# A change to a kernel

A Trainium2 kernel in raw Bass. Each change is traced through the code before it is run; then its result is given, and at the end why.

## The inputs

From the reference program:

~~~python
D_MODEL = 1024
BATCH = 1
SEQ = 512
DEPTH = 1
DEC_BATCH = 8
DEC_SEQ = 1
PAST_LEN = 2048
PAGE_SIZE = 128
D_MIX = 2 * D_MODEL
D_ATTN = D_MIX // 2
D_SSM = D_MIX - D_ATTN
MLA_HEADS = 8
QK_NOPE = 128
QK_ROPE = 64
V_HEAD = D_ATTN // MLA_HEADS
Q_RANK = 384
KV_RANK = 256
ROPE_THETA = 10000.0
SOFTMAX_SCALE = (QK_NOPE + QK_ROPE) ** -0.5
SSD_HEADDIM = 64
SSD_HEADS = D_SSM // SSD_HEADDIM
SSD_GROUPS = 2
HEADS_PER_GROUP = SSD_HEADS // SSD_GROUPS
D_STATE = 128
CONV_W = 4
CONV_DIM = D_SSM + 2 * SSD_GROUPS * D_STATE
CHUNK = 128
Q_BLOCK = 128
EPS = 1e-6
NEG_BIG = -1e30
SPLIT_POINTS = (Q_RANK,
                Q_RANK + KV_RANK,
                Q_RANK + KV_RANK + QK_ROPE,
                Q_RANK + KV_RANK + QK_ROPE + D_ATTN,
                Q_RANK + KV_RANK + QK_ROPE + D_ATTN + D_SSM,
                Q_RANK + KV_RANK + QK_ROPE + D_ATTN + D_SSM + CONV_DIM)
D_IN_PROJ = SPLIT_POINTS[-1] + SSD_HEADS
kernel_name = 'hymba_mla_ssd_decode_step'
~~~

The reference program's inputs, by name, type and shape:

~~~text
x_prompt: float32 [1, 512, 1024]
x_sample: float32 [8, 1, 1024]
cache_ckv: float32 [1, 160, 128, 256]
cache_krope: float32 [1, 160, 128, 64]
state_conv: float32 [1, 8, 3, 1536]
state_ssm: float32 [1, 8, 16, 64, 128]
page_table: int32 [8, 16]
norm_pre: float32 [1, 1024]
w_in: float32 [1, 1024, 4304]
q_a_norm: float32 [1, 384]
w_q_b: float32 [1, 384, 1536]
kv_a_norm: float32 [1, 256]
w_uk: float32 [1, 256, 8, 128]
w_uv: float32 [1, 256, 8, 128]
conv_w: float32 [1, 4, 1536]
conv_b: float32 [1, 1536]
dt_bias: float32 [1, 16]
a_log: float32 [1, 16]
d_skip: float32 [1, 16]
ssm_norm: float32 [1, 1024]
w_out: float32 [1, 2048, 1024]
norm_post: float32 [1, 1024]
~~~

## The kernel

This version passes the check below. Parts that the changes do not touch are left out, as marked.

~~~python
import concourse.bass as bass
from concourse import mybir
from contextlib import ExitStack
F = mybir.dt.float32
R = mybir.dt.float32r
I32 = mybir.dt.int32
ALU = mybir.AluOpType
ACT = mybir.ActivationFunctionType
AX = mybir.AxisListType
P = 128
D = 1024
NT, NB = 512, 8
TT = NT + NB
HALF = TT // 2
KD = D // P
H, NOPE, ROPE, VH = 8, 128, 64, 128
QR, KVR = 384, 256
SH, HD, GR, NS = 16, 64, 2, 128
CH, NCH = 128, 4
XT = 12
# ... lines 21 to 23 left out
SCALE = (NOPE + ROPE) ** -0.5
EPS = 1e-6
NEG = -1e30
# ... lines 27 to 34 stand in the diff
    UNIT0.append(_u)
# ... lines 36 to 41 stand in the diff
VSLOT = [divmod(min(16 * 19 + 32 * (n + 1) // 3 + 10, 16 * NIN - 1), 16) for n in range(NSTEP - 1)]
C_PRE, C_QA, C_KV, C_CW, C_CB, C_D, C_SN, C_PN = 0, 8, 11, 13, 61, 73, 81, 89
NCOL = 97
M_ID, M_ONE, M_TRI, M_MQ, M_ML = range(5)
T_E0, T_E1, T_RQ, T_RK = range(4)
NORM_TILES = [8, 3, 2, 4, 4, 16]
NORM_WIDTH = [D, QR, KVR, 512, 512, D]
SQ0 = [sum(NORM_TILES[:i]) for i in range(7)]
SUMS = [3, 2, 1, 0, 0, 12]
SUM0 = [sum(SUMS[:i]) for i in range(7)]
INV0 = [0, 2, 4, 6, 6, 6]
SHARE = 5
LAST = ((0, 4), (4, 7), (7, 8))
NOUT = 16
# ... lines 56 to 68 stand in the diff
for _i, _it in enumerate(ITEMS[:NIN]):
    if _it[0] == "in" and TILES[_it[1]][0] in "zx":
        (ZT if TILES[_it[1]][0] == "z" else XI)[TILES[_it[1]][1]] = _i
TB = TT * 4
A_, B_, C_, D_, K_ = 0, 16 * TB, 32 * TB, 44 * TB, 56 * TB
F_ = K_ + 4 * TB
G_ = F_ + 24576
H_ = G_ + 36864
def build(nc, a):
# ... lines 78 to 81 left out
    def sem(name):
        return ctx.enter_context(nc.semaphore(name))
# ... lines 84 to 105 left out
    xbc = at("xbc", [P, XT, TT], F, C_)
# ... lines 107 to 116 left out
    outp = at("outp", [P, 8, TT], F, D_ + 8 * TB)
# ... lines 118 to 120 left out
    w_hi = [at(f"w_hi{s}", [P, 1024], R, F_ + 8192 + 4096 * s) for s in range(2)]
    w_lo = [at(f"w_lo{s}", [P, 1024], R, F_ + 16384 + 4096 * s) for s in range(2)]
# ... lines 123 to 140 left out
    r_pre = at("r_pre", [P, TT], F, H_)
    xres_u = at("xres_u", [P, TT], F, H_ + TB)
    u = [at("u0", [P, TT], F, H_ + TB), at("u1", [P, TT], F, H_ + 2 * TB)]
    sq = [at("sq0", [P, TT], F, H_ + 3 * TB), at("sq1", [P, TT], F, H_ + 4 * TB)]
    xdte = [at("xdte0", [P, 512], F, H_ + 3 * TB), at("xdte1", [P, 512], F, H_ + 4 * TB)]
    sqs = at("sqs", [P, TT], F, H_ + 5 * TB)
# ... lines 147 to 151 left out
    for name, shape in (("cm", [P, 5, P]), ("cols", [P, NCOL]), ("rows", [P, 2, SH]), ("qlp", [P, 2, NB, 32]),
# ... lines 153 to 167 left out
        if name == "olT":
            gacc = at("gacc", [P, NT], F, o)
        if name == "qrl":
            orow = at("orow", [P, 2 * P], F, o)
        if name == "qru":
# ... lines 173 to 176 left out
            gsum = at("gsum", [P, GR, NB], F, o + 768)
# ... lines 178 to 181 left out
    cm, cols, rows, qlp, qrl, qru = (small[k] for k in ("cm", "cols", "rows", "qlp", "qrl", "qru"))
    ckbc, olT, xlast, dtt, acum, toend, ealast = (small[k] for k in ("ckbc", "olT", "xlast", "dtt", "acum", "toend", "ealast"))
    nmh, alpha, rs, lsum, epsc, nmx, rsum = (small[k] for k in ("nmh", "alpha", "rs", "lsum", "epsc", "nmx", "rsum"))
    ident_r = at("ident_r", [P, P], R, CM_ + 4 * P * M_MQ)
    mask_r = at("mask_r", [P, P], R, CM_ + 4 * P * M_ML)
    def col(c):
        return cols[:, c:c + 1]
    pm = ctx.enter_context(nc.psum_tensor("pm", [P, 4, 512], F))
    px = ctx.enter_context(nc.psum_tensor("px", [P, 4, 512], F))
# ... lines 191 to 201 left out
    s_dx, s_sts = sem("dx_loaded"), sem("conv_state_loaded")
# ... lines 203 to 207 left out
    a_mask, a_gf, a_out = sem("mask_rounded"), sem("group_factor_done"), sem("out_copied")
# ... lines 209 to 211 left out
    a_xhi, a_whi, a_sq, a_rt = sem("xw_hi_done"), sem("w_hi_done"), sem("squares_done"), sem("roots_done")
    a_qhi, a_dt, a_silu, a_tap = sem("qn_hi_done"), sem("dt_exp_done"), sem("silu_done"), sem("conv_tap_done")
    a_prob, a_ptb, a_zs = sem("sample_prob_done"), sem("ptb_copied"), sem("z_silu_done")
    a_cvs, a_bct, a_cp, a_dx = sem("conv_sample_silu"), sem("bc_t_copied"), sem("b_cb_copied"), sem("dx_exp_done")
# ... lines 216 to 223 left out
    v_cs, v_xdt, v_st, v_dm, v_y = sem("conv_sample_done"), sem("xdt_done"), sem("states_done"), sem("decay_cb_done"), sem("y_done")
    v_dot = sem("sample_dots_done")
# ... lines 226 to 238 left out
    p_bct, p_v, p_os, p_ring = sem("bc_transposed"), sem("v_full"), sem("o_sample_full"), sem("ring_full")
    p_or, a_or = sem("o_sample_rows_full"), sem("o_sample_rows_copied")
    p_s, p_o = sem("s_full"), sem("o_full")
    s_cols, s_rot, s_rows = sem("cols_loaded"), sem("rotations_loaded"), sem("rows_loaded")
    halves = [slice(0, HALF), slice(HALF, TT)]
    def slot(i):
        return i % 2 if i < NIN else (i - NIN + 2) % 4
    def loaded(i):
# ... lines 247 to 252 stand in the diff
        return 1 + RING_AT[use] % 2
    def steps(i, r=None):
        return [n for n, (item, k) in enumerate(SLOT) if item == i and r in (None, k // 8)]
    def sums(i, r):
        return [n for n, (item, k) in enumerate(VSLOT) if item == i and k // 8 == r]
# ... lines 258 to 263 left out
    def _(sp):
        def load_item(i):
            it, s = ITEMS[i], slot(i)
# ... lines 267 to 273 stand in the diff
                sp.wait_ge(v_wlo, i - 1)
            if it[0] == "in":
                sp.dma_start(w_raw[s], a["w_in"][it[1]]).then_inc(s_wl[s], 16)
            elif it[0] == "qb":
# ... lines 278 to 293 left out
        sp.dma_start(cm, a["cm"]).then_inc(s_const, 16)
# ... lines 295 to 325 left out
        def load_ea(t):
            if t >= 2:
                sp.wait_ge(v_y, t - 1)
# ... lines 329 to 331 left out
        def load_uk(h):
            if h >= 2:
                sp.wait_ge(p_ring, RING_AT["k", h - 2] + 1)
            sp.dma_start(w_uk[:, h % 2], a["w_uk"][:, h]).then_inc(s_ukl[h % 2], 16)
        def load_state(b):
            sp.dma_start(hring[b], a["ssm_state"][b]).then_inc(s_hl[b], 16)
        def load_bcs(b):
            if b >= 2:
                sp.wait_ge(v_dot, 8 * (b - 1))
                sp.wait_ge(v_h, 8 * (b - 1))
            sp.dma_start(bcs[b % 2], bc_dram.rearrange("(k b) n -> b k n", b=NB)[b].partition_broadcast(P))\
              .then_inc(s_bcs[b % 2], 16)
        def store_state(b):
            sp.wait_ge(v_h, 8 * b + 8)
            sp.dma_start(a["o_ssms"][b], hring[b]).then_inc(s_hs0 if b < 2 else s_hst, 16)
# ... lines 347 to 379 left out
        load_state(0)
        sp.wait_ge(p_st, 2 * NCH)
        load_state(1)
        sp.wait_ge(s_bcd, 16)
        sp.wait_ge(p_cb, 2)
        load_bcs(0)
        load_bcs(1)
        uk = {1: 4, 2: 5, 3: 6, 4: 7}
        for t in range(5):
            load_acb(2 * t + 6)
            load_acb(2 * t + 7)
            load_ea(t + 2)
            if t in uk:
                load_uk(uk[t])
# ... lines 394 to 416 stand in the diff
                sp.dma_start(xres_u, a["xT"][:, 7]).then_inc(s_xr, 16)
            load_item(i)
            if i in bc_after:
                load_bcs(bc_after[i])
            if i >= NIN + 20:
                store_state(i - NIN - 18)
        def store_out(h, m):
# ... lines 424 to 427 left out
            sp.dma_start(a["o_y"][:, m, halves[h]], outp[:, m, halves[h]]).then_inc(s_out, 16)
        for i in range(NIN + 26, len(ITEMS)):
# ... lines 430 to 432 left out
        for n, (m0, m1) in enumerate(LAST):
            sp.wait_ge(v_fin, SHARE + n + 1)
            sp.dma_start(a["o_y"][:, m0:m1, halves[1]], outp[:, m0:m1, halves[1]]).then_inc(s_out, 16)
# ... lines 436 to 440 left out
    def _(act):
        def hi(i):
            s, n = slot(i), 768 if ITEMS[i][0] == "qb" else 1024
            act.wait_ge(s_wl[s], loaded(i))
            if i >= NIN + 4 and ITEMS[i - 4][3] == 0:
                act.wait_ge(p_half, HALVES[i - 4])
# ... lines 447 to 453 stand in the diff
                act.wait_ge(p_acc, UNIT0[i - 1])
            act.activation(w_hi[s][:, 0:n], w_raw[s][:, 0:n], ACT.Copy).then_inc(a_whi, 1)
        def square(inst, j, src):
            n, width = SQ0[inst] + j, NT if inst in (3, 4) else TT
            if inst == 0:
                act.activation((sqa, sqb)[j // 4][:, j % 4, :], src, ACT.Square).then_inc(a_sq, 1)
                return
            if inst in (3, 4):
                t = n - SQ0[3]
# ... lines 463 to 469 left out
            act.activation(sq[n % 2][:, 0:width], src, ACT.Square).then_inc(a_sq, 1)
        def out_square(j):
            h, m = j // 8, j % 8
            if j == 0:
                act.wait_ge(g_sqg, 6)
            if m >= 2:
# ... lines 476 to 483 stand in the diff
        def root(inst, dst):
            for h in range(2):
                act.wait_ge(p_ss, (2 * inst if inst < 5 else 6) + h + 1)
                act.activation(dst[:, halves[h]], px[:, h, 0:HALF], ACT.Sqrt, bias=epsc, scale=1.0 / NORM_WIDTH[inst])\
                   .then_inc(a_rt, 1)
        def group_log(g, dst):
            act.wait_ge(p_ring, RING_AT["sum", g] + 1)
            act.activation(dst[:, 0:NT], pm[:, bank(("sum", g)), :], ACT.Ln, bias=epsc, scale=1.0 / NORM_WIDTH[3 + g])\
               .then_inc(a_ring, 1)
        def group_factor(g, dst):
            act.wait_ge(a_ring, RING_AT["sum", g] + 1)
            act.activation(dst[:, 0:NT], dst[:, 0:NT], ACT.Exp, scale=-0.5).then_inc(a_gf, 1)
        def tap(t):
# ... lines 497 to 499 left out
            act.activation(u[t % 2][:, 0:NT], xbc[:, t, 0:NT], ACT.Copy, scale=col(C_CW + 4 * t + 3)).then_inc(a_tap, 1)
        def silu_x(t):
            act.wait_ge(v_conv, t + 1)
            act.wait_ge(g_last, t + 1)
            act.activation(xbc[:, t, 0:NT], u[t % 2][:, 0:NT], ACT.Silu, bias=col(C_CB + t)).then_inc(a_silu, 1)
# ... lines 505 to 507 left out
        def copy_ptb(n):
# ... lines 509 to 511 left out
            act.activation(ptb[:, n % 2, :], px[:, 2, 0:P], ACT.Copy).then_inc(a_ptb, 1)
# ... lines 513 to 524 left out
        def x_high(k):
            act.wait_ge(s_x[k // 2], 16)
            act.activation(xw_hi[:, k, :], xraw[:, k, :], ACT.Copy, scale=col(C_PRE + k)).then_inc(a_xhi, 1)
        def first_hi(i):
            act.wait_ge(s_wl[i], 16)
            for part in range(2):
                c = slice(512 * part, 512 * part + 512)
                act.activation(w_hi[i][:, c], w_raw[i][:, c], ACT.Copy).then_inc(a_whi, 1)
# ... lines 533 to 544 left out
        for i in range(NIN):
# ... lines 546 to 562 left out
            if i == 6:
                root(2, r_kv)
                for k in range(3):
                    act.wait_ge(v_qa, k + 1)
                    act.activation(qn_hi[:, k, :], first[:, k, :], ACT.Copy, scale=col(C_QA + k)).then_inc(a_qhi, 1)
# ... lines 568 to 572 left out
            if i == 11:
                act.wait_ge(s_const, 16)
                act.activation(mask_r, cm[:, M_MQ, :], ACT.Copy).then_inc(a_mask, 1)
                act.wait_ge(a_mask, 1)
                act.activation(ident_r, cm[:, M_ID, :], ACT.Copy).then_inc(a_mask, 1)
# ... lines 578 to 593 left out
            if i in (ZT[7] + 1, ZT[11] + 1):
                for t in range(4, 8) if i == ZT[7] + 1 else range(8, 12):
                    silu_z(t)
                if i == ZT[11] + 1:
                    act.wait_ge(v_cs, 1)
                    act.wait_ge(g_last, XT)
                    act.activation(xbc[:, 0:8, NT:TT], cvs[:, 0, 0:8], ACT.Silu).then_inc(a_cvs, 1)
                    act.activation(cvs[:, 1], cvs[:, 0], ACT.Silu).then_inc(a_cvs, 1)
        copy_ptb(NSTEP - 1)
        def decays(h):
            act.wait_ge(s_acb[h % 6], 16 * (h // 6 + 1))
            for c in range(NCH):
                x = dec[h % 6][:, CH * c:CH * c + CH]
                last = act.activation(x, x, ACT.Relu, bias=acum[:, SH * c + h:SH * c + h + 1], scale=-1.0)
            last.then_inc(a_fall, 1)
            act.wait_ge(a_fall, h + 1)
            act.activation(dec[h % 6], dec[h % 6], ACT.Exp, scale=-1.0).then_inc(a_dec, 1)
        def state_decay(n):
            b = n // 2
            act.wait_ge(s_hl[b], 16)
            for t in range(4 * (n % 2), 4 * (n % 2) + 4):
                act.activation(hring[b][:, t, :], hring[b][:, t, :], ACT.Copy, scale=dxs[:, 1, t, b:b + 1]).then_inc(a_h, 1)
        def gated_square(t):
            act.wait_ge(g_gate, t + 1)
            square(3 + t // 4, t % 4, xbc[:, t, 0:NT])
        def exp_ea(t):
            act.wait_ge(s_ea[t % 2], 32 * (t // 2 + 1))
            act.activation(ea[:, t % 2, :], ea[:, t % 2, :], ACT.Exp).then_inc(a_ea, 1)
        def copy_v(n):
            act.wait_ge(p_v, n + 1)
            act.activation(v[:, n % 4, 512 * (n // 4):512 * (n // 4) + 512], pm[:, 2 + n % 2, :], ACT.Copy).then_inc(a_v, 1)
        def copy_k(h):
            act.wait_ge(p_ring, RING_AT["k", h] + 1)
            if h >= 2:
                act.wait_ge(p_s, 4 * (h - 1))
            act.activation(kn[:, h % 2, :], pm[:, bank(("k", h)), :], ACT.Copy).then_inc(a_ring, 1)
        def exps(h, b):
            n_ = 4 * h + b
            act.wait_ge(v_m, n_ + 1)
            if h >= 2:
                act.wait_ge(p_ring, RING_AT["t", h - 2, 3] + 1)
            i0, n, k = poff(b), P * (b + 1), 4 * (h % 2) + b
            act.activation(pr[:, h % 2, i0:i0 + n], px[:, n_ % 3, 0:n], ACT.Exp, bias=nmx[:, k:k + 1], accum_out=rsum[:, k:k + 1])\
               .then_inc(a_p, 1)
        def copy_pt(h, b):
            act.wait_ge(p_ring, RING_AT["t", h, b] + 1)
            if h:
                act.wait_ge(p_o, 4 * h + b - 3)
            act.activation(pt[:, toff(b):toff(b) + 512 - P * b], pm[:, bank(("t", h, b)), 0:512 - P * b], ACT.Copy)\
               .then_inc(a_ring, 1)
        def mix_high(h):
            act.wait_ge(v_mix, h + 1)
            act.activation(mix_hi[:, h, 0:NT], u[h % 2][:, 0:NT], ACT.Copy).then_inc(a_mhi, 1)
        def ssm_high(t):
            act.wait_ge(v_gm, t + 1)
            act.activation(mix_hi[:, 8 + t, 0:NT], xbc[:, t, 0:NT], ACT.Copy).then_inc(a_shi, 1)
        for k in range(2):
            act.wait_ge(p_b, k + 1)
            act.activation(btok[:, 2 * k:2 * k + 2], px[:, k, :].rearrange("p (c g n) -> p c g n", c=2, g=2), ACT.Copy)\
# ... lines 653 to 655 left out
        for n in range(8):
            copy_v(n)
            if 2 <= n <= 6:
                decays(n - 2)
        act.wait_ge(p_bct, 1)
        act.activation(u[1][0:32, 0:P], px[0:32, 3, 0:P], ACT.Copy).then_inc(a_bct, 1)
        exp_ea(0)
        exp_ea(1)
        act.wait_ge(s_dx, 64)
        act.activation(dxs[:, 1], dxs[:, 1], ACT.Exp).then_inc(a_dx, 1)
        copy_k(0)
# ... lines 667 to 672 stand in the diff
        act.activation(mix_hi[:, 0:H, NT:TT], zs, ACT.Copy).then_inc(a_zh, 1)
        decays(5)
# ... lines 675 to 740 stand in the diff
    def _(dve):
        order = [0]
        def link(ins):
            order[0] += 1
            ins.then_inc(v_order, 1)
            dve.wait_ge(v_order, order[0])
        def lo(i):
            s, n = slot(i), 768 if ITEMS[i][0] == "qb" else 1024
# ... lines 749 to 754 stand in the diff
            it = ITEMS[i]
            for r in range(UNIT0[i + 1] - UNIT0[i]):
                due = [(SLOT[n], sample_max, n) for n in steps(i, r)] + [(VSLOT[n], sample_sum, n) for n in sums(i, r)]
                for _, do, n in sorted(due, key=lambda d: d[0]):
                    do(n)
                    if do is sample_sum and n == NPAGE:
# ... lines 761 to 763 left out
                src = pm[:, n % 4, 0:HALF]
                if it[0] == "in":
                    kind, k = TILES[it[1]]
                    dst = {"qa": lambda: first[:, k, :], "c": lambda: first[:, 3 + k, :], "kd": lambda: first[:, 5, :],
                           "z": lambda: z[:, k, :], "x": lambda: xbc[:, k, :]}[kind]()
                    if i < 3:
                        dve.tensor_copy(dst[:, halves[h]], src).then_inc(v_ev, 1)
                    else:
                        dve.tensor_tensor(dst[:, halves[h]], src, r_pre[:, halves[h]], ALU.mult).then_inc(v_ev, 1)
                else:
                    dve.tensor_scalar(q[:, 2 * it[1] + r // 2, halves[h]], src, SCALE, None, ALU.mult).then_inc(v_ev, 1)
        def inverse(inst, r, parts=(0, 1)):
            for h in parts:
                x = r[:, halves[h]]
                dve.wait_ge(a_rt, TOT0[inst] + h + 1)
# ... lines 779 to 792 left out
        def rope_q(r):
# ... lines 794 to 801 left out
            dve.tensor_tensor(q[:, 8 + r, :], q[:, 8 + r, :], sq[0], ALU.add).then_inc(v_rq, 1)
# ... lines 803 to 838 left out
        def sample_conv():
            dve.wait_ge(s_sts, 16)
            dve.wait_ge(a_rt, 6)
# ... lines 842 to 868 left out
        for j in range(1, 4):
            dve.wait_ge(a_sq, 4 + j + 1)
# ... lines 871 to 874 left out
        for i in range(NIN):
# ... lines 876 to 878 left out
            if i == 2:
                inverse(0, r_pre)
                dve.wait_ge(v_ev, 6)
                for k in range(3):
                    dve.tensor_tensor(first[:, k, :], first[:, k, :], r_pre, ALU.mult).then_inc(v_fs, 1)
# ... lines 884 to 901 left out
            if i == 10:
# ... lines 903 to 908 left out
                dve.tensor_tensor(dtw[0:NB, 0, 64:80], px[0:NB, 0, 64:80], rows[0:NB, 0, :], ALU.add).then_inc(v_aux, 1)
# ... lines 910 to 951 left out
            if i == 17:
# ... lines 953 to 959 left out
                dve.tensor_copy(qru[64:128, :, 0:H].rearrange("p b (t e) -> p t e b", e=2), dup[64:128]).then_inc(v_aux, 1)
# ... lines 961 to 975 left out
        def scaled_x(n):
            c, g = n // 2, n % 2
            dve.wait_ge(p_x, n + 1)
            dve.tensor_tensor(wide(xdt[:, c, 512 * g:512 * g + 512]), wide(pm[:, n % 2, :]), head_wide(dtt, c, g), ALU.mult)\
               .then_inc(v_xdt, 1)
        def state(n):
# ... lines 982 to 986 left out
            if c:
                dve.tensor_tensor(st[:, c, cs], u[0][:, 0:512], px[:, n % 2, :], ALU.add).then_inc(v_st, 1)
# ... lines 989 to 991 left out
        def head(h):
            dve.wait_ge(a_dec, h + 1)
            dve.tensor_tensor(dec[h % 6], dec[h % 6], cbt[:, h // 8, :], ALU.mult).then_inc(v_dm, 1)
# ... lines 995 to 1002 stand in the diff
        def state_update(n):
            b, g = n // 2, n % 2
            if n == 0:
                dve.wait_ge(v_dx, 1)
            dve.wait_ge(s_bcs[b % 2], 16 * (b // 2 + 1))
            dve.wait_ge(a_h, 4 * n + 4)
            for t in range(4 * g, 4 * g + 4):
                dve.scalar_tensor_tensor(hring[b][:, t, :], bcs[b % 2][:, g, :], dxs[:, 0, t, b:b + 1], hring[b][:, t, :], ALU.mult, ALU.add).then_inc(v_h, 1)
# ... lines 1011 to 1017 stand in the diff
            dve.wait_ge(v_dot, 8 * NB)
            link(dve.tensor_tensor(gs, xbc[:, 0:8, NT:TT], cols[:, C_D:C_D + 8].unsqueeze(2).to_broadcast([P, 8, NB]), ALU.mult))
            link(dve.tensor_tensor(gs, gs, ys, ALU.add))
            link(dve.tensor_tensor(gs, gs, z[:, 8:16, NT:TT], ALU.mult))
            link(dve.tensor_tensor(gq, gs, gs, ALU.mult))
            dve.tensor_reduce(gsum, gq.rearrange("p (g t) b -> p g b t", g=GR), AX.X, ALU.add).then_inc(v_gs, 1)
        def sample_norm():
            dve.wait_ge(a_rt, 7)
            link(dve.reciprocal(r_pre[:, 0:GR * NB], r_pre[:, 0:GR * NB]))
            link(dve.tensor_tensor(gs, gs, cols[:, C_SN:C_SN + 8].unsqueeze(2).to_broadcast([P, 8, NB]), ALU.mult))
            dve.tensor_tensor(gs.rearrange("p (g t) b -> p g t b", g=GR), gs.rearrange("p (g t) b -> p g t b", g=GR),
                              r_pre[:, 0:GR * NB].rearrange("p (g b) -> p g b", g=GR).unsqueeze(2).to_broadcast([P, GR, 4, NB]),
                              ALU.mult).then_inc(v_sn, 1)
            dve.wait_ge(v_sn, 1)
            dve.wait_ge(a_mhi, H + 1)
# ... lines 1033 to 1043 left out
        def gated(h):
# ... lines 1045 to 1047 left out
            dve.wait_ge(p_o, 4 * h + 4)
            dve.tensor_tensor(b[:, 0:NT], pm[:, 3, :], z[:, h, 0:NT], ALU.mult).then_inc(v_mix, 1)
        def mix_low(h):
            dve.wait_ge(a_mhi, h + 1)
            dve.tensor_tensor(mixlo_a[:, h, 0:NT], u[h % 2][:, 0:NT], mix_hi[:, h, 0:NT].bitcast(F), ALU.subtract).then_inc(v_mla, 1)
        def ssm_low(t):
            dve.wait_ge(a_shi, t + 1)
            dve.tensor_tensor(mixlo_s[:, t, 0:NT], xbc[:, t, 0:NT], mix_hi[:, 8 + t, 0:NT].bitcast(F), ALU.subtract).then_inc(v_mls, 1)
# ... lines 1056 to 1062 stand in the diff
            dve.tensor_tensor(cbt[:, g, :].rearrange("p (c l) -> p c l", c=NCH),
                              px[:, 2 + g, :].rearrange("p (c l) -> p c l", c=NCH),
                              cm[:, M_TRI:M_TRI + 1, :].to_broadcast([P, NCH, CH]), ALU.mult).then_inc(v_cb, 1)
# ... lines 1066 to 1068 left out
        for n in range(2 * NCH):
# ... lines 1070 to 1072 left out
            if n >= 5:
                head(n - 5)
        state(2 * NCH - 1)
        for h in range(3, 5):
            head(h)
        dve.wait_ge(p_os, 1)
        dve.tensor_tensor(z[:, 0:H, NT:TT], z[:, 0:H, NT:TT],
                          px[:, 3, 0:2 * P].rearrange("p (h b k) -> p h b k", h=H, k=4)[:, :, :, 0], ALU.mult).then_inc(v_os, 1)
        dve.wait_ge(v_os, 1)
        dve.tensor_copy(zs, z[:, 0:H, NT:TT]).then_inc(v_zs, 1)
        dve.wait_ge(a_cvs, 2)
        dve.wait_ge(a_dx, 1)
        dve.tensor_tensor(dxs[:, 0], xbc[:, 0:8, NT:TT], dxs[:, 0], ALU.mult).then_inc(v_dx, 1)
        dve.wait_ge(v_os, 1)
        for b in range(4):
            mask_max(0, b)
            if b:
# ... lines 1090 to 1105 stand in the diff
            else:
                dve.wait_ge(a_zh, 1)
# ... lines 1108 to 1127 stand in the diff
        lo(NIN + 1)
# ... lines 1129 to 1134 stand in the diff
            dve.wait_ge(a_out, 8 + m1)
            dve.tensor_tensor(x, x, r_pre[:, halves[1]].unsqueeze(1).to_broadcast([P, m1 - m0, HALF]), ALU.mult).then_inc(v_scaled, 1)
            dve.wait_ge(v_scaled, SHARE + n + 1)
            dve.tensor_tensor(x, x, xres_g[:, m0:m1, halves[1]] if m1 < 8 else xres_u[:, halves[1]].unsqueeze(1), ALU.add)\
               .then_inc(v_fin, 1)
        def finish(h, m):
            x = outp[:, m, halves[h]]
            dve.wait_ge(a_out, 8 * h + m + 1)
            dve.tensor_tensor(x, x, r_pre[:, halves[h]], ALU.mult).then_inc(v_scaled, 1)
        def residual(h, m):
# ... lines 1145 to 1171 stand in the diff
        inverse(5, r_pre, (1,))
        for n in range(len(LAST)):
            finish_last(n)
    @block.gpsimd
    def _(pool):
        pool.memset(epsc, EPS).then_inc(g_init, 1)
# ... lines 1178 to 1185 left out
        def total(inst):
            for j in range(SUMS[inst]):
                pool.wait_ge(a_sq, SQ0[inst] + j + 2)
# ... lines 1189 to 1193 left out
                pool.tensor_tensor(sqs, first_in, sq[(SQ0[inst] + j + 1) % 2], ALU.add).then_inc(g_sq, 1)
        for j in range(3):
            pool.wait_ge(a_sq, j + 2)
            if j:
                pool.wait_ge(g_sq, j)
            pool.tensor_tensor(sqs, sqa[:, 0, :] if j == 0 else sqs, sqa[:, j + 1, :], ALU.add).then_inc(g_sq, 1)
        for inst in range(1, 3):
            total(inst)
        for t in range(XT):
            pool.wait_ge(v_ev, UNIT0[XI[t]] + 2)
            pool.tensor_copy(xlast[:, t, :], xbc[:, t, NT - 3:TT]).then_inc(g_last, 1)
# ... lines 1205 to 1213 left out
        def norm(h, b):
# ... lines 1215 to 1217 left out
            pool.tensor_scalar(x, x, rsum[:, k:k + 1], 0.0, ALU.mult, ALU.add).then_inc(g_n, 1)
        def gate(t):
            pool.wait_ge(v_y, t + 1)
            pool.wait_ge(a_zs, 16)
            pool.tensor_tensor(xbc[:, t, 0:NT], xbc[:, t, 0:NT], z[:, 8 + t, 0:NT], ALU.mult).then_inc(g_gate, 1)
        def add_square(t):
            if t % 4 == 0:
# ... lines 1225 to 1253 stand in the diff
            if j == 0:
                pool.wait_ge(p_ss, 6)
                pool.wait_ge(v_gm, 8)
            pool.wait_ge(g_sq, SUM0[5] + 6 * h + j)
            pool.tensor_tensor(sqs[:, hs], sq[SQ0[5] % 2][:, hs] if j == 0 else sqs[:, hs],
                               sq[(SQ0[5] + j + 1) % 2][:, hs], ALU.add).then_inc(g_sq, 1)
        def out_finish(h, m):
            x, n = outp[:, m, halves[h]], (8 - SHARE) * h + m - SHARE
            if m == SHARE:
                pool.wait_ge(s_xr, 32)
                pool.wait_ge(v_r, INV0[5] + h + 1)
                pool.wait_ge(a_out, 8 * h + 8)
            pool.tensor_tensor(x, x, r_pre[:, halves[h]], ALU.mult).then_inc(g_scaled, 1)
            pool.wait_ge(g_scaled, n + 1)
            pool.tensor_tensor(x, x, (xres_g[:, m] if m < 7 else xres_u)[:, halves[h]], ALU.add).then_inc(g_fin, 1)
        for i in range(NIN, NIN + NOUT):
# ... lines 1270 to 1277 left out
    def _(pe):
        def three(out, wl, wh, xl, xh, start, stop):
            pe.matmul(out, wl, xh, start=start, stop=False)
            pe.matmul(out, wh, xl, start=False, stop=False)
            return pe.matmul(out, wh, xh, start=False, stop=stop)
        def project(i):
# ... lines 1284 to 1288 left out
            for r in range(UNIT0[i + 1] - UNIT0[i]):
# ... lines 1290 to 1293 left out
                xl, xh = (xw_lo, xw_hi) if it[0] == "in" else (qn_lo, qn_hi)
# ... lines 1295 to 1323 left out
        def norm_total(inst):
# ... lines 1325 to 1328 left out
            if inst:
                pe.wait_ge(a_rt, TOT0[inst])
            for h in range(2):
                if inst == 0:
                    pe.matmul(px[:, h, 0:HALF], cm[:, M_ONE, :], sqb[:, 0, halves[h]], start=True, stop=False)
                pe.matmul(px[:, h, 0:HALF], cm[:, M_ONE, :], sqs[:, halves[h]], start=inst != 0, stop=True).then_inc(p_ss, 1)
        def out_norm_total(h):
            pe.wait_ge(g_sq, SUM0[5] + 6 * h + 6)
            pe.wait_ge(a_rt, 7)
            pe.matmul(px[:, h, 0:HALF], cm[:, M_ONE, :], sqs[:, halves[h]], start=True, stop=False)
            pe.wait_ge(a_sq, SQ0[5] + 8 * h + 8)
            pe.matmul(px[:, h, 0:HALF], cm[:, M_ONE, :], sq[(SQ0[5] + 7) % 2][:, halves[h]], start=False, stop=True).then_inc(p_ss, 1)
# ... lines 1341 to 1355 left out
        def prob_t(n):
# ... lines 1357 to 1361 left out
            pe.transpose(px[:, 2, 0:P], psm[:, n % 2, :], cm[:, M_ID, :]).then_inc(p_tr, 1)
# ... lines 1363 to 1375 left out
        def extras(i):
# ... lines 1377 to 1380 left out
            if i == 7:
                pe.wait_ge(s_rot, 64)
                pe.wait_ge(a_rt, 6)
# ... lines 1384 to 1387 left out
            if i == 10:
# ... lines 1389 to 1391 left out
                pe.transpose(px[0:NB, 0, 64:80], first[0:SH, 5, NT:TT], cm[0:SH, M_ID, 0:SH]).then_inc(p_aux, 1)
            if i == 12:
                pe.wait_ge(v_dt, 2)
                pe.matmul(px[:, 1, 0:64], cm[:, M_TRI, :], dtw[:, 5, 0:64], start=True, stop=True)
                pe.matmul(px[:, 1, 64:128], cm[:, M_ONE, :], dtw[:, 5, 0:64], start=True, stop=True).then_inc(p_aux, 1)
# ... lines 1397 to 1483 left out
        def y_pair(t):
            g = t // 4
            pe.wait_ge(v_dm, 2 * t + 2)
            pe.wait_ge(v_st, 2 * NCH)
            pe.wait_ge(v_xdt, 2 * NCH)
            if t:
                pe.wait_ge(v_y, t)
            for c in range(NCH):
                for hh in range(2):
                    h = 2 * t + hh
                    pe.matmul(px[64 * hh:64 * hh + 64, 3, CH * c:CH * c + CH], xdt[:, c, HD * h:HD * h + HD],
                              dec[h % 6][:, CH * c:CH * c + CH], start=True, stop=True)
            for c in range(1, NCH):
                last = pe.matmul(pm[:, 0, CH * c:CH * c + CH], st[:, c - 1, P * t:P * t + P],
                                 xbc[:, 10 + g, CH * c:CH * c + CH], start=True, stop=True)
            last.then_inc(p_y, 1)
        def ring_bank(use):
            n = RING_AT[use]
            if n >= 2:
                pe.wait_ge(a_ring, n - 1)
            return pm[:, 1 + n % 2, :]
# ... lines 1505 to 1511 stand in the diff
            for r in range(2):
                last = pe.matmul(out, w_uk[:, h % 2, r, :], ckv[:, r, 0:NT], start=r == 0, stop=r == 1)
            last.then_inc(p_ring, 1)
        def scores(h, blocks):
            pe.wait_ge(a_ring, RING_AT["k", h] + 1)
# ... lines 1517 to 1526 left out
        def probs_t(h, kb):
# ... lines 1528 to 1532 left out
            last.then_inc(p_ring, 1)
        def outs(h, kb):
            pe.wait_ge(a_ring, RING_AT["t", h, kb] + 1)
# ... lines 1536 to 1538 left out
            pe.matmul(pm[:, 3, P * kb:NT], v[:, kb, VH * h:VH * h + VH], pt[:, toff(kb):toff(kb) + NT - P * kb],
                      start=kb == 0, stop=kb == 3).then_inc(p_o, 1)
# ... lines 1541 to 1549 left out
        pe.transpose(px[0:32, 3, 0:P], cvs[:, 1, 8:12, :], cm[:, M_ID, :]).then_inc(p_bct, 1)
# ... lines 1551 to 1553 left out
        for g in range(2):
            for r in range(2):
                for j in range(4):
                    h = 4 * g + j
                    last = pe.matmul(px[32 * j:32 * j + 32, 3, KVR + P * g:KVR + P * g + P],
                                     olT[:, r, :, :].rearrange("p g n -> p (g n)")[:, h:2 * P:H],
# ... lines 1560 to 1564 left out
        for g in range(2):
            last = pe.transpose(px[:, 3, P * g:P * g + P], orow[:, P * g:P * g + P], cm[:, M_ID, :])
        last.then_inc(p_os, 1)
        pe.wait_ge(v_st, 2 * NCH)
        scores(0, range(4))
        pe.wait_ge(v_os, 1)
        pe.wait_ge(a_v, 8)
# ... lines 1572 to 1579 stand in the diff
                scores(h + 1, (3,))
            if h in PAIRS:
                y_pair(PAIRS[h][0])
            if h + 2 < H:
                keys(h + 2)
            outs(h, 0)
            probs_t(h, 2)
            outs(h, 1)
# ... lines 1588 to 1601 stand in the diff
                elif n == 3:
                    pe.wait_ge(v_mix, H)
                else:
                    pe.wait_ge(a_ring, len(RING) - 2 + n)
            if (h, m, k2) == (1, 0, 1):
                pe.wait_ge(v_mls, 9)
            xl = (mixlo_a, mixlo_s)[k2]
            for k in range(8):
# ... lines 1610 to 1625 stand in the diff
def laid_out(x_prompt, x_sample, cache_ckv, cache_krope, state_conv, state_ssm, page_table, norm_pre, w_in,
             q_a_norm, w_q_b, kv_a_norm, w_uk, w_uv, conv_w, conv_b, dt_bias, a_log, d_skip, ssm_norm, w_out,
             norm_post):
# ... lines 1629 to 1640 left out
    wq = w_q_b[0].reshape(QR, H, NOPE + ROPE)
# ... lines 1642 to 1689 left out
def kernel(**inputs):
# ... lines 1691 to 1704 left out
    y, ck, kr, xl = rows_of(got["o_y"]), rows_of(got["o_ckv"]), got["o_kr"].T, rows_of(got["o_xlast"])
# ... lines 1706 to 1711 left out
~~~

## The check

Each version is built for the chip and then run in the instruction-level simulator with its race detector on. The run must end, and the outputs must be finite and agree with the reference within bounds. A version can fail by a data race, a semaphore race, a deadlock, NaN or inf, wrong values, a read of memory that it has not written, or a refusal by the build. The simulator fills memory that was never written with NaN and refuses most reads of bytes that still belong to an earlier tile. The race detector takes semaphore waits and drains, with what follows from them, as order. Queue order serves between TensorE's matmuls and transposes, except in the row-tile case below; on another engine it does not order a compute instruction's write after an earlier compute instruction's read, whatever the distance. It also counts as data races, when nothing orders them, two engines on one PSUM bank and 32-partition quadrant, reads included; two matmuls from different row tiles of one tiling mode into one bank and quadrant; and two Pool instructions in which different Q7 cores both read or both write the same 16 partitions, the cores being counted from each operand's start partition. A wait on an engine's compute instruction covers its earlier compute instructions. Most reads of SBUF or PSUM bytes last written under another tensor's name are refused, padding included.

## Change 1, to the kernel above

~~~diff
--- before.py
+++ after.py
@@ -27,8 +27,8 @@
 TILES = ([("qa", k) for k in range(3)] + [("c", k) for k in range(2)] + [("kd", 0)]
          + [("z", k) for k in range(4)] + [("x", k) for k in range(XT)] + [("z", k) for k in range(4, 16)])
 ITEMS = ([("in", j) for j in range(10)] + [("qb", j) for j in range(6)] + [("in", j) for j in range(10, 34)]
-         + [("out", h, m, k) for h in range(2) for m0 in (0, 4, 5, 6, 7) for k in range(2)
-            for m in (range(4) if m0 == 0 else (m0,))])
+         + [("out", h, m, k) for h, ms in enumerate(((range(4), (4,), (5,), (6,), (7,)), (range(6), (6,), (7,))))
+            for run in ms for k in range(2) for m in run])
 NIN = 40
 UNIT0, _u = [], 0
 for _it in ITEMS:
@@ -36,6 +36,7 @@
     _u += {"in": 2, "qb": 4, "out": _it[3] if _it[0] == "out" else 0}[_it[0]]
 UNIT0.append(_u)
 NIN_UNITS = UNIT0[NIN]
+BANKS = [[0, 1, 2, 3, 0, 1, 2, 3], [0, 1, 2, 3, 6, 7, 0, 1]]
 HALVES = [sum(it[0] == "out" and it[3] == 0 for it in ITEMS[:i + 1]) for i in range(len(ITEMS))]
 NSTEP = 2 * NPAGE
 SLOT = [divmod(16 * 19 + 3 + 32 * n // 3, 16) for n in range(NSTEP)]
@@ -56,13 +57,20 @@
 TOT0 = [0, 2, 4, 6, 6, 7]
 RING = [("k", 0), ("k", 1)]
 for _h in range(H):
-    RING += ([("sum", 0)] if _h == 6 else []) + [("t", _h, 0), ("t", _h, 1)]
-    RING += ([("k", _h + 2)] if _h + 2 < H else []) + [("t", _h, 2), ("t", _h, 3)]
+    RING += [("t", _h, 0), ("t", _h, 1)] + ([("k", _h + 2)] if _h + 2 < H else []) + [("t", _h, 2), ("t", _h, 3)]
+    RING += [("sum", 0)] if _h == 5 else []
 RING += [("sum", 1)]
 RING_AT = {use: n for n, use in enumerate(RING)}
-PAIRS = {0: (0, 1), **{s: (s + 1,) for s in range(1, 7)}}
-HEAD_QUAD = {s: s - 1 for s in range(1, 7)}
-ITEM_QUADS = {NIN + k: 6 + n for n, k in enumerate((3, 4, 6, 7, 9, 10, 11, 12, 14, 15))}
+PAIRS = {0: (0, 1), 1: (2, 3), 2: (4,), 3: (5,), 4: (6,), 5: (7,)}
+FALLS = {1: ((6, 7), (8, 9)), 2: ((10,), (11,)), 3: ((12,), (13,)), 4: ((14,), (15,))}
+MASKS = {2: (8, 9), 3: (11,), 4: (13,), 5: (15,)}, {1: (6, 7), 2: (10,), 3: (12,), 4: (14,)}
+EXP_EA = {1: 2, 2: 4, 3: 5, 4: 6, 5: 7}
+SQUARES = {1: (0, 1), 2: (2, 3), 3: (4,), 4: (5,), 5: (6,), 6: (7,)}
+GATES = {1: (1,), 2: (3,)}, {0: (0,), 1: (2,), 2: (4,), 3: (5,), 4: (6,), 5: (7,)}
+ADDS = {1: (1,), 2: (2,), 3: (3,), 4: (5,), 5: (6,), 6: (7,)}
+STATE_DECAYS = {0: (1, 2), 2: (3,), 3: (4,), 4: (5,)}
+DOTTED, PAIRED = [0, 4, 4, 8, 8, 12, 16, 20], [1, 3, 5, 6, 7, 8]
+ITEM_QUADS = {NIN + k: 7 + n for n, k in enumerate((3, 4, 6, 7, 9, 10, 12, 13, 15))}
 (X_KR, X_DT, X_AC, X_ACT, X_CK, X_RQ, X_QL, X_SELF) = (1, 2, 3, 4, 5, 6, 10, 11)
 ZT = {}
 XI = {}
@@ -247,6 +255,9 @@
         if i < NIN:
             return 16 * (i // 2 + 1)
         return 16 * ((i - NIN) // 4 + 1 + (NIN // 2 if slot(i) < 2 else 0))
+    def out_bank(h, m):
+        k = BANKS[h][m]
+        return (pm, px)[k // 4][:, k % 4, 0:HALF]
     def item_quads(i):
         return [ITEM_QUADS[i]] if i in ITEM_QUADS else []
     def bank(use):
@@ -267,7 +278,7 @@
             if i >= NIN + 4:
                 sp.wait_ge(v_wlo, i - 3)
             elif i >= NIN + 2:
-                sp.wait_ge(p_o, 4 * H)
+                sp.wait_ge(p_o, 4 * H - 3 + i - NIN - 2)
             elif i >= NIN:
                 sp.wait_ge(p_y, 8)
             elif i >= 2:
@@ -394,23 +405,26 @@
             if t == 1:
                 sp.wait_ge(s_ssm, 16)
                 load_state(2)
-        load_bcs(2)
+            if t == 3:
+                load_bcs(2)
+                store_state(0)
         load_ea(7)
-        store_state(0)
         load_bcs(3)
         store_state(1)
         sp.wait_ge(p_y, 8)
+        load_state(3)
         load_item(NIN)
         sp.wait_ge(s_hs0, 32)
         load_item(NIN + 1)
-        for b in range(3, NB):
+        for b in range(4, NB):
             load_state(b)
         load_bcs(4)
         sp.wait_ge(s_out, 48)
         load_item(NIN + 2)
         load_item(NIN + 3)
+        sp.wait_ge(p_o, 4 * H)
         sp.dma_start(xres_g, a["xT"][:, 0:7]).then_inc(s_xr, 16)
-        bc_after = {NIN + 13: 5, NIN + 16: 6, NIN + 19: 7}
+        bc_after = {NIN + 11: 5, NIN + 14: 6, NIN + 17: 7}
         for i in range(NIN + 4, NIN + 26):
             if i == NIN + 14:
                 sp.wait_ge(v_mla, 8)
@@ -447,7 +461,7 @@
             elif i >= NIN + 4:
                 act.wait_ge(p_acc, UNIT0[i - 3])
             elif i >= NIN + 2:
-                act.wait_ge(p_o, 4 * H)
+                act.wait_ge(p_o, 4 * H - 1 + i - NIN - 2)
             elif i >= NIN:
                 act.wait_ge(p_y, 8)
             elif i >= 2:
@@ -476,8 +490,8 @@
                 act.wait_ge(g_sq, SUM0[5] + 6 * h + max(m - 2, 1))
             elif h:
                 act.wait_ge(p_ss, 7)
-            act.activation(sq[(SQ0[5] + j) % 2][:, halves[h]], pm[:, j % 4, 0:HALF], ACT.Square).then_inc(a_sq, 1)
-            act.activation(outp[:, m, halves[h]], pm[:, j % 4, 0:HALF], ACT.Copy, scale=col(C_PN + m)).then_inc(a_out, 1)
+            act.activation(sq[(SQ0[5] + j) % 2][:, halves[h]], out_bank(h, m), ACT.Square).then_inc(a_sq, 1)
+            act.activation(outp[:, m, halves[h]], out_bank(h, m), ACT.Copy, scale=col(C_PN + m)).then_inc(a_out, 1)
         def out_root(h):
             act.wait_ge(p_ss, 7 + h)
             act.activation(r_pre[:, halves[h]], px[:, h, 0:HALF], ACT.Sqrt, bias=epsc, scale=1.0 / D).then_inc(a_rt, 1)
@@ -667,6 +681,7 @@
         act.wait_ge(p_or, 1)
         act.activation(orow, px[:, 3, KVR:2 * KVR], ACT.Copy).then_inc(a_or, 1)
         copy_k(1)
+        state_decay(0)
         for b in range(4):
             exps(0, b)
         act.wait_ge(v_zs, 1)
@@ -675,66 +690,79 @@
         for s in range(H - 1):
             exps(s + 1, 0)
             exps(s + 1, 1)
-            if s == 6:
-                group_log(0, r_pre)
             copy_pt(s, 0)
             exps(s + 1, 2)
-            if s == 6:
-                group_factor(0, r_pre)
             copy_pt(s, 1)
             if s:
                 mix_high(s - 1)
-                exp_ea(s + 1)
+            if s in EXP_EA:
+                exp_ea(EXP_EA[s])
+            if s in (1, 2):
+                gated_square(SQUARES[s][0])
+            if s in FALLS:
+                decays(FALLS[s][0][0])
+            exps(s + 1, 3)
             if s == 1:
-                gated_square(0)
-            if 1 <= s <= 5:
-                decays(2 * s + 4)
-            exps(s + 1, 3)
-            if s:
-                gated_square(s)
+                decays(7)
+            if s >= 3:
+                gated_square(SQUARES[s][0])
             if s + 2 < H:
                 copy_k(s + 2)
+            if s == 6:
+                ssm_high(0)
+                ssm_high(1)
             copy_pt(s, 2)
+            if s == 6:
+                state_decay(6)
             copy_pt(s, 3)
-            if 1 <= s <= 5:
-                decays(2 * s + 5)
-            if s + 1 in HEAD_QUAD:
-                state_decay(HEAD_QUAD[s + 1])
+            if s == 5:
+                group_log(0, r_pre)
+                group_factor(0, r_pre)
+            if s == 1:
+                exp_ea(3)
+            if s in FALLS:
+                for h in FALLS[s][1]:
+                    decays(h)
+            if s in (1, 2):
+                gated_square(SQUARES[s][1])
+            for n in STATE_DECAYS.get(s, ()):
+                state_decay(n)
+        hi(NIN)
         copy_pt(H - 1, 0)
         copy_pt(H - 1, 1)
-        hi(NIN)
         mix_high(H - 2)
         copy_pt(H - 1, 2)
         copy_pt(H - 1, 3)
-        gated_square(H - 1)
-        ssm_high(0)
-        ssm_high(1)
+        ssm_high(2)
         hi(NIN + 1)
         mix_high(H - 1)
-        ssm_high(2)
         ssm_high(3)
         hi(NIN + 2)
+        group_log(1, gacc)
+        group_factor(1, gacc)
+        hi(NIN + 3)
+        ssm_high(4)
+        hi(NIN + 4)
+        ssm_high(5)
+        ssm_high(6)
+        hi(NIN + 5)
+        ssm_high(7)
         for i in range(NIN, len(ITEMS)):
-            if i + 3 < len(ITEMS):
+            if NIN + 6 <= i + 3 < len(ITEMS):
                 hi(i + 3)
-            if i == NIN:
-                group_log(1, sqs)
-                group_factor(1, sqs)
-            if i in (NIN + 1, NIN + 2):
-                for t in range(2):
-                    ssm_high(4 + 2 * (i - NIN - 1) + t)
             for n in item_quads(i):
                 state_decay(n)
             if ITEMS[i][3] == 1:
                 act.wait_ge(p_acc, UNIT0[i + 1])
                 out_square(8 * ITEMS[i][1] + ITEMS[i][2])
-            if i == NIN + NOUT + 1:
+            if i == NIN + NOUT + 2:
                 act.wait_ge(p_tot, 1)
-                act.activation(r_pre[:, 0:GR * NB], px[:, 2, 0:GR * NB], ACT.Sqrt, bias=epsc, scale=1.0 / 512).then_inc(a_rt, 1)
-            if i == NIN + NOUT + 2:
+                act.activation(r_pre[:, 0:GR * NB], px[:, 1, 480:480 + GR * NB], ACT.Sqrt, bias=epsc, scale=1.0 / 512)\
+                   .then_inc(a_rt, 1)
+            if i == NIN + NOUT + 3:
                 act.wait_ge(v_sn, 1)
                 act.activation(mix_hi[:, 8:16, NT:TT], gs, ACT.Copy).then_inc(a_mhi, 1)
-            if i == NIN + NOUT + 3:
+            if i == NIN + NOUT + 5:
                 out_root(0)
         out_root(1)
     @block.vector
@@ -749,6 +777,8 @@
             if i == NIN:
                 dve.wait_ge(s_hs0, 32)
             dve.wait_ge(a_whi, i + 3)
+            if i in (NIN + 2, NIN + 3):
+                dve.wait_ge(p_o, 4 * H)
             dve.tensor_tensor(w_lo[s][:, 0:n], w_raw[s][:, 0:n], w_hi[s][:, 0:n].bitcast(F), ALU.subtract)\
                .then_inc(v_wlo, 1)
         def evac(i):
@@ -995,8 +1025,8 @@
         def y_pair(t):
             dve.wait_ge(p_y, t + 1)
             dve.wait_ge(a_ea, t + 1)
-            if t >= 3:
-                dve.wait_ge(v_dot, 4 * (t - 2))
+            if t:
+                dve.wait_ge(v_dot, DOTTED[t])
             link(dve.scalar_tensor_tensor(xbc[:, t, 0:NT], xbc[:, t, 0:NT], col(C_D + t), px[:, 3, :], ALU.mult, ALU.add))
             link(dve.tensor_tensor(yt[:, CH:NT], pm[:, 0, CH:NT], ea[:, t % 2, :], ALU.mult))
             dve.tensor_tensor(xbc[:, t, CH:NT], xbc[:, t, CH:NT], yt[:, CH:NT], ALU.add).then_inc(v_y, 1)
@@ -1011,7 +1041,7 @@
         def dots(n):
             b, g = n // 2, n % 2
             dve.wait_ge(v_h, 4 * n + 4)
-            dve.wait_ge(v_y, min(n + 3, 8))
+            dve.wait_ge(v_y, PAIRED[n] if n < 6 else 8)
             link(dve.tensor_tensor(prod, hring[b][:, 4 * g:4 * g + 4, :], bcs[b % 2][:, 2 + g:3 + g, :].to_broadcast([P, 4, NS]), ALU.mult))
             dve.tensor_reduce(ys[:, 4 * g:4 * g + 4, b:b + 1], prod, AX.X, ALU.add).then_inc(v_dot, 4)
         def sample_gate():
@@ -1056,7 +1086,7 @@
         def group_scale(t):
             dve.wait_ge(a_gf, t // 4 + 1)
             dve.wait_ge(a_sq, SQ0[3] + t + 1)
-            dve.scalar_tensor_tensor(xbc[:, t, 0:NT], xbc[:, t, 0:NT], col(C_SN + t), (r_pre, sqs)[t // 4][:, 0:NT],
+            dve.scalar_tensor_tensor(xbc[:, t, 0:NT], xbc[:, t, 0:NT], col(C_SN + t), (r_pre, gacc)[t // 4][:, 0:NT],
                                      ALU.mult, ALU.mult).then_inc(v_gm, 1)
         def masked_cb(g):
             dve.wait_ge(p_cb, g + 1)
@@ -1090,16 +1120,15 @@
                 inverse_sum(0, b - 1)
         inverse_sum(0, 3)
         for s in range(H - 1):
-            n = HEAD_QUAD.get(s)
             mask_max(s + 1, 0)
             mask_max(s + 1, 1)
-            if 2 <= s <= 6:
-                head(2 * s + 3)
+            for h in MASKS[0].get(s, ()):
+                head(h)
             inverse_sum(s + 1, 0)
             mask_max(s + 1, 2)
             inverse_sum(s + 1, 1)
-            if n is not None:
-                state_update(n)
+            if s < 6:
+                state_update(s)
             mask_max(s + 1, 3)
             if s:
                 mix_low(s - 1)
@@ -1108,20 +1137,24 @@
                 dve.tensor_tensor(mixlo_a[:, 0:H, NT:TT], zs, mix_hi[:, 0:H, NT:TT].bitcast(F), ALU.subtract)
                 head(5)
             inverse_sum(s + 1, 2)
-            y_pair(PAIRS[s][0])
-            if 1 <= s <= 5:
-                head(2 * s + 4)
+            if s in PAIRS:
+                y_pair(PAIRS[s][0])
+            for h in MASKS[1].get(s, ()):
+                head(h)
+            if s == 6:
+                group_scale(0)
+                group_scale(1)
             inverse_sum(s + 1, 3)
-            if n is not None:
-                dots(n)
             if s == 6:
-                for t in range(4):
-                    group_scale(t)
+                group_scale(2)
+                group_scale(3)
+                state_update(6)
+            dots(s)
             gated(s)
-            if s == 0:
-                y_pair(1)
+            if s < 2:
+                y_pair(PAIRS[s][1])
+        mix_low(H - 2)
         lo(NIN)
-        mix_low(H - 2)
         ssm_low(0)
         ssm_low(1)
         gated(H - 1)
@@ -1129,6 +1162,18 @@
         mix_low(H - 1)
         ssm_low(2)
         ssm_low(3)
+        lo(NIN + 2)
+        group_scale(4)
+        lo(NIN + 3)
+        group_scale(5)
+        ssm_low(4)
+        lo(NIN + 4)
+        group_scale(6)
+        ssm_low(5)
+        group_scale(7)
+        ssm_low(6)
+        lo(NIN + 5)
+        ssm_low(7)
         def finish_last(n):
             m0, m1 = LAST[n]
             x = outp[:, m0:m1, halves[1]]
@@ -1145,27 +1190,20 @@
             x = outp[:, m, halves[h]]
             dve.wait_ge(v_scaled, SHARE * h + m + 1)
             dve.tensor_tensor(x, x, (xres_g[:, m] if m < 7 else xres_u)[:, halves[h]], ALU.add).then_inc(v_fin, 1)
-        lo(NIN + 2)
         for i in range(NIN, len(ITEMS)):
-            if i + 3 < len(ITEMS):
+            if NIN + 6 <= i + 3 < len(ITEMS):
                 lo(i + 3)
-            if i in (NIN + 2, NIN + 3):
-                ssm_low(2 * (i - NIN))
-                ssm_low(2 * (i - NIN) + 1)
-            if i in (NIN + 1, NIN + 2):
-                group_scale(2 * (i - NIN) + 2)
-                group_scale(2 * (i - NIN) + 3)
             for n in item_quads(i - 1):
                 state_update(n)
                 dots(n)
             if i == NIN + NOUT + 1:
                 sample_gate()
-            if i == NIN + NOUT + 2:
+            if i == NIN + NOUT + 3:
                 sample_norm()
-            if i == NIN + NOUT + 4:
+            if i == NIN + NOUT + 6:
                 inverse(5, r_pre, (0,))
                 dve.wait_ge(s_xr, 32)
-            done = i - NIN - NOUT - 5
+            done = i - NIN - NOUT - 7
             if 0 <= done < SHARE:
                 finish(0, done)
                 residual(0, done)
@@ -1225,29 +1263,24 @@
                 return
             pool.wait_ge(a_sq, SQ0[3] + t + 1)
             n = 3 * (t // 4) + t % 4 - 1
-            if n == 3:
-                pool.wait_ge(p_ring, RING_AT["sum", 0] + 1)
             if n:
                 pool.wait_ge(g_sqg, n)
-            pool.tensor_tensor(gacc, sq[SQ0[3] % 2][:, 0:NT] if t % 4 == 1 else gacc, sq[(SQ0[3] + t) % 2][:, 0:NT], ALU.add)\
+            total = (gacc, sqs[:, 0:NT])[t // 4]
+            pool.tensor_tensor(total, sq[SQ0[3] % 2][:, 0:NT] if t % 4 == 1 else total, sq[(SQ0[3] + t) % 2][:, 0:NT], ALU.add)\
                 .then_inc(g_sqg, 1)
         for b in range(4):
             norm(0, b)
         for s in range(H - 1):
             norm(s + 1, 0)
             norm(s + 1, 1)
-            if s == 6:
-                add_square(5)
-            if s:
-                gate(s)
+            for t in GATES[0].get(s, ()):
+                gate(t)
             norm(s + 1, 2)
             norm(s + 1, 3)
-            if s == 0:
-                gate(0)
-            elif s != 5:
-                add_square(s)
-        gate(H - 1)
-        add_square(H - 1)
+            for t in GATES[1].get(s, ()):
+                gate(t)
+            for t in ADDS.get(s, ()):
+                add_square(t)
         def out_add(h, j):
             hs = halves[h]
             pool.wait_ge(a_sq, SQ0[5] + 8 * h + j + 2)
@@ -1505,7 +1538,7 @@
         def group_sum(g):
             out = ring_bank(("sum", g))
             pe.wait_ge(g_sqg, 3 * g + 3)
-            pe.matmul(out, cm[:, M_ONE, :], gacc, start=True, stop=True).then_inc(p_ring, 1)
+            pe.matmul(out, cm[:, M_ONE, :], (gacc, sqs[:, 0:NT])[g], start=True, stop=True).then_inc(p_ring, 1)
         def keys(h):
             out = ring_bank(("k", h))
             pe.wait_ge(s_ukl[h % 2], 16 * (h // 2 + 1))
@@ -1572,8 +1605,6 @@
         for h in range(H):
             if h + 1 < H:
                 scores(h + 1, range(3))
-            if h == 6:
-                group_sum(0)
             probs_t(h, 0)
             probs_t(h, 1)
             if h + 1 < H:
@@ -1588,14 +1619,21 @@
             probs_t(h, 3)
             outs(h, 2)
             outs(h, 3)
-            if h == 0:
-                y_pair(1)
+            if h < 2:
+                y_pair(PAIRS[h][1])
+            if h == 5:
+                group_sum(0)
+        group_sum(1)
         for i in range(NIN, len(ITEMS)):
             s, (_, h, m, k2) = slot(i), ITEMS[i]
             n = 8 * h + m
             pe.wait_ge(v_wlo, i + 1)
             if k2 == 0:
-                if n >= 4:
+                if n >= 14:
+                    pe.wait_ge(a_out, n - 5)
+                elif n in (12, 13):
+                    pe.wait_ge(v_y, 8)
+                elif n >= 4:
                     pe.wait_ge(a_out, n - 3)
                 elif n == 0:
                     pe.wait_ge(v_y, 8)
@@ -1610,16 +1648,14 @@
                 if n == 0:
                     pe.wait_ge((v_mla, v_mls)[k2], k + 1)
                 c = slice(P * k, P * k + P)
-                last = three(pm[:, n % 4, 0:HALF], w_lo[s][:, c], w_hi[s][:, c], xl[:, k, halves[h]],
+                last = three(out_bank(h, m), w_lo[s][:, c], w_hi[s][:, c], xl[:, k, halves[h]],
                              mix_hi[:, 8 * k2 + k, halves[h]], k2 == 0 and k == 0, k2 == 1 and k == 7)
             last.then_inc(p_acc if k2 == 1 else p_half, 1)
-            if i == NIN:
-                group_sum(1)
-            if i == NIN + NOUT + 1:
+            if i == NIN + NOUT + 2:
                 pe.wait_ge(v_gs, 1)
-                pe.matmul(px[:, 2, 0:GR * NB], cm[:, M_ONE, :], gsum.rearrange("p g b -> p (g b)"), start=True, stop=True)\
+                pe.matmul(px[:, 1, 480:480 + GR * NB], cm[:, M_ONE, :], gsum.rearrange("p g b -> p (g b)"), start=True, stop=True)\
                   .then_inc(p_tot, 1)
-            if i == NIN + NOUT + 2:
+            if i == NIN + NOUT + 4:
                 out_norm_total(0)
         out_norm_total(1)
     return ctx
~~~

### Trace

1. Diff in order.
 - `ITEMS`: half 0 runs (0-3),4,5,6,7; half 1 runs (0-5),6,7; still 32 items.
 - `BANKS`, `out_bank`: half 1 uses pm 0-3, px 2, px 3, pm 0, pm 1.
 - `RING`: `("sum", 0)` moves behind head 5. `PAIRS`, `FALLS`, `MASKS`, `EXP_EA`, `SQUARES`, `GATES`, `ADDS`, `STATE_DECAYS`, `DOTTED`, `PAIRED`, `ITEM_QUADS` place the SSD work.
 - SP: items NIN+2 and NIN+3 wait on `p_o` 29 and 30; `load_bcs(2)`, `store_state(0)`, `load_state(3)` move earlier; `bc_after` shifts.
 - ACT: `hi` waits `p_o` 31 and 32; `out_square` uses `out_bank`; `state_decay(0)` goes before `exps(0, b)`; decays, squares, logs and highs move; the sample root reads `px[:, 1, 480:496]`.
 - DVE: `lo` gains a `p_o` wait; `y_pair` and `dots` waits come from tables; `group_scale` uses gacc for group 1.
 - Pool: group 1 is summed in sqs. PE: `group_sum` moves, new bank waits, `p_tot` in px 1.

2. Output banks. n=12 and 13 go to px 2 and px 3 after `v_y` 8. px 3 was last read by the DVE `y_pair(7)`, covered by that wait. px 2 was read by `exps`; the later probabilities and `outs(7, ...)` depend on those. n=14 waits `a_out` 9, which is the copy of n=8 from pm 0; n=15 waits 10, the copy of n=9 from pm 1. n=4 to 11 keep n-3, four tiles back. All reuse is covered.

3. Ring. `len(RING)` = 2+32+6+2 = 42. Index 40 is `("t",7,3)` in pm 1, and index 41 is sum 1 in pm 2. n=1 waits `a_ring` 41 and n=2 waits 42, which match. ACT copies t50, t51, k7, t52, t53, then logs sum 0, and PE issues in the same order. Group 0 needs `g_sqg` 3; Pool adds t=1,2,3 at s=1,2,3. No cycle.

4. y and dots. DVE s=0: pair 0, dots 0, pair 1 (`v_dot` 4). s=1: pair 2 (needs 4), dots 1 (`v_y` 3), pair 3 (needs 8). s=2: pair 4 (8), dots 2 (`v_y` 5). s=5: pair 7 needs 20, and dots 4 gives it; dots 5 needs `v_y` 8. Every threshold is reached by an earlier instruction.

5. Heads. Heads 6,7 run at s=1, 8,9,10 at s=2, 11,12 at s=3, 13,14 at s=4 and 15 at s=5. ACT order is 6 to 15 too. PE `y_pair(4)` needs `v_dm` 10, given early in s=2. `exp_ea(3)` needs `load_ea(3)`, hence `v_y` 2, from the end of s=0. Does `load_bcs(2)` at SP t=3 block? It needs `v_dot` 8, after s=1, and only pieces for later steps queue behind it. No deadlock.

6. Gates. `GATES[0]` is {1:1, 2:3} and `GATES[1]` is {0:0, 1:2, 2:4, ...}, so the gates run 0,1,...,7 and `g_gate` counts properly. The waits inside `square` for t≥2 are left out.

7. Weight items. NIN+2 waits `p_o` 29 = outs(7,0), NIN+3 waits 30, `hi` 31 and 32, `lo` 32. This fits four 4096-byte pages of v being freed in order. The placement of v is left out, so the overlap cannot be settled here.

8. Tail. Quads 7 to 15 sit at items 3,4,6,7,9,10,12,13,15. `load_bcs(5)` comes after item NIN+11's load, whose wait is `v_wlo` NIN+8 = lo(NIN+7), done at DVE i=NIN+4 just before dots 7. `sample_gate` at NIN+17 comes after dots 15 at NIN+16. PE `p_tot` is after NIN+18, ACT's root at NIN+18, `sample_norm` at NIN+19, and `v_mls` 9 is needed at NIN+22. px 1 columns 480:496 are read before `a_rt` 7, which `out_norm_total` awaits. Clean.

9. gacc and sqs. ACT's log into gacc follows PE's `group_sum(0)` read. Pool's later write to sqs waits `v_gm` 8, which follows `a_gf` 2 and the sum 1 matmul. Whether another tensor shares sqs at `H_ + 5 * TB` during attention is in left-out lines.

10. `state_decay(0)`. It reads `scale=dxs[:, 1, t, b:b + 1]`. The writer is `act.activation(dxs[:, 1], dxs[:, 1], ACT.Exp).then_inc(a_dx, 1)`, also on ACT. What orders them? Before the change the decay sat behind `exps(0, b)`, whose `act.wait_ge(v_m, n_ + 1)` follows DVE's `dve.wait_ge(a_dx, 1)`, issued before the first `mask_max(0, b)`. That round trip supplied the order. Now the waits between writer and reader are: `copy_k(0)` on `p_ring` 1, `p_or` 1, `copy_k(1)` on `p_ring` 2, and `s_hl[0]` 16. None is `a_dx` or a DVE semaphore.

11. Could `p_ring` 2 carry it through PE? That would need PE to have waited, directly or through another engine, on ACT at or after the Exp, for example on `a_or`, before `keys(1)`. `ring_bank` for use 1 has no wait, since `if n >= 2` is false. The call sites of `keys(0)` and `keys(1)` are left out. ACT's order copy_k(0), orow, copy_k(1) suggests that `keys(1)` fills the gap ahead of PE's `a_or` wait, which gives no order, though this is not printed. `p_or` itself precedes the orow copy. `s_hl[0]` belongs to a load on SP, and the lines just ahead of it are left out.

12. Does ACT queue order suffice? The Trainium skill's VectorE page says that a same-engine read-after-write is not made safe by the queue, and names a ScalarE accumulator output used as the next op's `scale` as read stale. Several ACT instructions stand between here, so the chip may read correctly. The detector, however, counts waits and drains. The kernel itself waits for its own engine across long distances: `if n == 0: dve.wait_ge(v_dx, 1)` in `state_update`, `a_fall` in `decays`, `a_ring` in `group_factor`. The read of `dxs[:, 1]` has no such wait.

13. Other moved accesses. `load_state(3)` loses the `s_hs0` 32 wait but keeps `p_y` 8; where hring[3] lies is left out. `ssm_high(0)` now writes `mix_hi[:, 8]` during head 6, with its placement unseen too. Neither is counted as a fault.

14. Weighing. Counts, banks and rings close. The one unordered pair on the printed lines is ACT's Exp into `dxs[:, 1]` against `state_decay(0)`'s scale read, because hoisting it past `exps(0, 0)` dropped the only visible path through `a_dx` and `v_m`. The forecast is a data race there; the main uncertainty is the unseen place of `keys(1)`.

Verdict before the run: it fails with a data race (chance of passing: 30 in 100).

### Result

The version failed with a data race.

~~~text
RaceCondition: Single-core race (core 0)
READ(dxs_140) without proper synchronization with prior op WRITE(dxs_140) which is Activation instruction #256, but this READ is only synchronized with Activation instructions through #253.
Prior Instruction I-2006 : ACT Activation wait:S[dx_loaded]>=64 out=[dt.float32@dxs_140_set+64:[[128, 128], [1, 64]]] in=[dt.float32@dxs_140_set+64:[[128, 128], [1, 64]], 0, 1, 0] func=ActivationFunctionType.Exp  update:S[dx_exp_done]++1
Current Instruction I-2014 : ACT Activation wait:S[state_loaded0]>=16 out=[dt.float32@hring0_53_set:[[1024, 128], [1, 128]]] in=[dt.float32@hring0_53_set:[[1024, 128], [1, 128]], 0, dt.float32@dxs_140_set+64:[[128, 128], [1, 1]], 0] func=ActivationFunctionType.Copy  update:S[state_decayed]++1
~~~

## Trying a fix

Step 10 found this fault. The message pairs I-2006, the Exp numbered #256, with I-2014, `state_decay(0)`, which is synchronized only through #253. A repair can supply `a_dx` 1 before that first scale read, while keeping the decay's early place; later decays follow it.

~~~diff
--- before.py
+++ after.py
@@ -625,4 +625,6 @@
         def state_decay(n):
             b = n // 2
+            if n == 0:
+                act.wait_ge(a_dx, 1)
             act.wait_ge(s_hl[b], 16)
             for t in range(4 * (n % 2), 4 * (n % 2) + 4):
~~~

The Exp raises `a_dx` and was issued earlier on the same engine, without needing the decay, so the new wait orders the read and cannot deadlock. It changes no count and takes no space. The remaining risk is a second fault behind the first: the early `ssm_high(0)`, the weight pages over v, `load_state(3)` or sqs could overlap tensors whose places are left out. A pass is still the more likely outcome. Chance of passing: 72 in 100.

The patched version passed the check.

The run confirms that waiting for `a_dx` 1 before the first decay removes the race, and no second fault showed in the check; the patched version was not run on a chip. It cures the fault: the read starts only after the completed Exp. The wait asks for no instruction later than the Exp and keeps the decay ahead of `exps(0, b)`, so no part of the change is given up. The overlaps feared in the forecast rested on left-out lines.

## Why change 1 failed

The rule comes from the check: waits and drains count as order, and ACT queue order does not. Before the change, `exps(0, 0)` stood ahead of the first decay and waited for `v_m`, which DVE raised only after its own `dve.wait_ge(a_dx, 1)`. The Trainium skill's VectorE page reports stale reads between consecutive operations; here three ACT copies intervene, so harm on a chip is unsettled.

The trace in hindsight. Step 10 decided it and holds. Step 1 is wrong that `("sum", 0)` moves in `RING`: both forms put it between `("t", 5, 3)` and `("t", 6, 0)`. What moves is the issue of `group_sum(0)` on PE, now ahead of `scores(7, range(3))`, and the log and factor on ACT. The counts of step 3 do not change. Step 12 is wrong in one detail: of its three examples only the `v_dx` wait spans a long distance. The `a_fall` wait in `decays` follows its producer directly, and so does the `a_ring` wait in `group_factor` after the change. They still show the kernel waiting on its own engine, so the conclusion stands.

Step 11 rested partly on a guess, since the calls of `keys(0)` and `keys(1)` are left out. The message settles it: neither `p_ring` 2 nor `p_or` carried order as far as the Exp.

Step 7 (placement of v), step 9 (what shares the bytes of sqs) and step 13 (placement of hring[3] and `mix_hi`) stayed open on left-out lines. The patched version keeps those parts of the change and passes, so the check objects to none of them.

To carry over. When an instruction on an engine other than TensorE is hoisted above others on its own queue, list the waits between it and that engine's earlier accesses that conflict with its own, the write of a per-partition `scale` included. Check whether the order came only from a round trip through another engine, as here through `a_dx` and `v_m`.
